# A change to a kernel

A Trainium2 kernel in raw Bass. Each change is traced through the code before it is run; then its result is given, and at the end why.

## The inputs

From the reference program:

~~~python
D_MODEL = 2048
BATCH = 1
SEQ = 512
DEPTH = 2
D_FOURIER = D_MODEL // 4
FOURIER_GROUP = 128
N_FOURIER_GROUPS = D_FOURIER // FOURIER_GROUP
D_DIFF = D_MODEL // 2
DIFF_HEAD_DIM = 128
DIFF_HALF_DIM = DIFF_HEAD_DIM // 2
N_DIFF_HEADS = D_DIFF // DIFF_HEAD_DIM
D_GMLP = D_MODEL - D_FOURIER - D_DIFF
GMLP_GROUP = 128
N_GMLP_GROUPS = D_GMLP // GMLP_GROUP
CHUNK = 128
SPLIT_SIZES = (D_FOURIER, D_FOURIER, D_DIFF, D_DIFF, D_DIFF, D_DIFF, D_GMLP, D_GMLP, D_GMLP)
D_IN = sum(SPLIT_SIZES)
N_BUCKETS = 32
MAX_DISTANCE = 128
Q_BLOCK = 128
EPS = 1e-6
kernel_name = "hybrid_fourier_diffattn_sgu_encoder"
_drawn_inputs = setup_inputs
def setup_inputs(seed: int = 0) -> dict:
    key = jax.random.key(seed)
    ks = jax.random.split(key, 13)
    nrm = jax.random.normal
    x = nrm(ks[0], (BATCH, SEQ, D_MODEL), jnp.float32)
    w_in = nrm(ks[1], (DEPTH, D_MODEL, D_IN), jnp.float32) * D_MODEL ** -0.5
    pre_gain = 1.0 + 0.02 * nrm(ks[2], (DEPTH, D_MODEL), jnp.float32)
    post_gain = 1.0 + 0.02 * nrm(ks[3], (DEPTH, D_MODEL), jnp.float32)
    w_fourier = nrm(ks[4], (DEPTH, D_FOURIER, D_FOURIER), jnp.float32) * D_FOURIER ** -0.5
    lambda_qk = 0.1 * nrm(ks[5], (DEPTH, 4, DIFF_HALF_DIM), jnp.float32)
    diff_out_gain = 1.0 + 0.02 * nrm(ks[6], (DEPTH, D_DIFF), jnp.float32)
    sg_v_gain = 1.0 + 0.02 * nrm(ks[7], (DEPTH, D_GMLP), jnp.float32)
    w_spatial = nrm(ks[8], (DEPTH, N_GMLP_GROUPS, CHUNK, CHUNK), jnp.float32) * CHUNK ** -0.5
    b_spatial = 1.0 + 0.02 * nrm(ks[9], (DEPTH, N_GMLP_GROUPS, CHUNK), jnp.float32)
    w_out = nrm(ks[10], (DEPTH, D_MODEL, D_MODEL), jnp.float32) * D_MODEL ** -0.5
    rel_bias = 0.5 * nrm(ks[11], (N_BUCKETS, N_DIFF_HEADS), jnp.float32)
    return {"x": x, "w_in": w_in, "pre_gain": pre_gain, "post_gain": post_gain,
            "w_fourier": w_fourier, "lambda_qk": lambda_qk, "diff_out_gain": diff_out_gain,
            "sg_v_gain": sg_v_gain, "w_spatial": w_spatial, "b_spatial": b_spatial,
            "w_out": w_out, "rel_bias": rel_bias}
def setup_inputs(seed=0):
    import zlib
    import numpy as np
    out = dict(_drawn_inputs(seed))
    spreads = {}
    factors = {}
    for name, (base, spread) in spreads.items():
        noise = np.random.default_rng([zlib.crc32(name.encode()), seed]).standard_normal(out[name].shape)
        drawn = base * np.exp(spread * noise) if base else spread * noise
        out[name] = __import__('jax').numpy.asarray(drawn.astype(out[name].dtype))
    for name, factor in factors.items():
        out[name] = (out[name] * factor).astype(out[name].dtype)
    return out
~~~

## The kernel

This version passes the check below. Parts that the changes do not touch are left out, as marked.

~~~python
import math
from contextlib import ExitStack
import concourse.bass as bass
from concourse import mybir
ALU = mybir.AluOpType
ACT = mybir.ActivationFunctionType
AX = mybir.AxisListType
F32 = mybir.dt.float32
F32R = mybir.dt.float32r
P = 128
PIECES = 16
RING = 4
RAW = 2
PIECE = 512
def hybrid_encoder(nc, x, w_in, pre_gain, post_gain, w_fourier, lambda_qk, diff_out_gain,
                   sg_v_gain, w_spatial, b_spatial, w_out, rel_bias,
                   dft_pos, dft_chan, bucket_hot, identity, out):
    _, S, D = x.shape
    DEPTH, _, D_IN = w_in.shape
    DF = w_fourier.shape[1]
    DA = diff_out_gain.shape[1]
    DG = sg_v_gain.shape[1]
    NB, H = rel_bias.shape
    NT = S // P
    KT = D // P
    NG = DF // P
    HALF = P // 2
    NK = S // 2 + 2
    WIN = 2 * S - P
    EPS = 1e-6
    SLABS = D_IN // 512 + D // 512
    WPL = SLABS * PIECES
    assert (S, D, D_IN, DF, DA, DG, H) == (512, 2048, 6656, 512, 1024, 512, 8)
    FIRST_OUT = D_IN // 512
    S_CG, S_U, S_V = 2 + H, 3 + H, 4 + H
    COL = dict(a_in=0, a_gate=DF, q=2 * DF, k=2 * DF + DA, v=2 * DF + 2 * DA, b_gate=2 * DF + 3 * DA,
               u=2 * DF + 4 * DA, v_sg=2 * DF + 4 * DA + DG, c_gate=2 * DF + 4 * DA + 2 * DG)
    lambda_init = [0.8 - 0.6 * math.exp(-0.3 * l) for l in range(DEPTH)]
    bias_rows = nc.dram_tensor("bias_rows", [H, 2 * S], F32).ap()
    bias_tiles = nc.dram_tensor("bias_tiles", [H, P, WIN], F32).ap()
    with ExitStack() as ctx:
        at = [(nc.sbuf_base + 31) // 32 * 32]
        def place(name, shape, dt=F32, over=None):
            size = 4
            for n in shape[1:]:
                size *= n
            offset = at[0] if over is None else over
            if over is None:
                at[0] += (size + 31) // 32 * 32
                assert at[0] <= nc.sbuf_usable_end, name
            return nc.alloc_sbuf_tensor_at(name, shape, dt, offset=offset)
        KB = 1024
        ht_at = at[0]
# ... lines 54 to 73 left out
        out_gain = place("out_gain", [P, DEPTH, H])
        neg_lam = place("neg_lam", [P, 1])
        init = place("init", [P, DEPTH])
        keep = place("keep", [P, DEPTH])
        gates = place("gates", [P, NG, S])
# ... lines 79 to 89 left out
        o_sb = place("o_sb", [P, NT, P])
        bias_tile = place("bias_tile", [P, WIN])
        stats = place("stats", [P, 144])
        assert at[0] <= nc.sbuf_usable_end
# ... lines 94 to 102 left out
        sq_junk = place("sq_junk", [P, D], over=wk)
        hot_sb = place("hot_sb", [NB, 2 * S], over=wk + 16 * KB)
        rel_sb = place("rel_sb", [NB, H], over=wk + 20 * KB)
        rows_sb = place("rows_sb", [H, 2 * S], over=wk + 8 * KB)
        lq_sb = place("lq_sb", [P, 4, HALF], over=wk + 12 * KB)
        lp_sb = place("lp_sb", [P, 2, HALF], over=wk + 14 * KB)
        xss, xms, xrt, xr = (stats[:, i:i + 4] for i in (0, 4, 8, 12))
        yss = stats[:, 16:32].rearrange("p (o t) -> p o t", o=4)
# ... lines 111 to 117 left out
        oss, oms, ort, ofac = (stats[:, i:i + 4] for i in (104, 108, 112, 116))
        lam_s, lam_e = stats[:, 120:122], stats[:, 122:124]
        bank = [ctx.enter_context(nc.psum_tensor(f"bank{i}", [P, 512], F32)) for i in range(8)]
        def sem(name):
            return ctx.enter_context(nc.semaphore(name))
        hot_in = sem("hot_in")
        consts_in = sem("consts_in")
        lq_in = sem("lq_in")
        gains_in = sem("gains_in")
        rows_ps = sem("rows_ps")
        rows_up = sem("rows_up")
        rows_out = sem("rows_out")
        tiles_out = sem("tiles_out")
        lam_step = sem("lam_step")
        lam_exp = sem("lam_exp")
        init_set = sem("init_set")
        x_ready = [sem(f"x_ready{t}") for t in range(NT)]
# ... lines 135 to 144 left out
        w_hi = sem("w_hi")
        w_lo = sem("w_lo")
        w_used = sem("w_used")
        dft_in = sem("dft_in")
# ... lines 149 to 178 left out
        on = sem("on")
# ... lines 180 to 189 left out
        vg_up = sem("vg_up")
        vn = sem("vn")
        v_rt = sem("v_rt")
        mixed = sem("mixed")
        yc = sem("yc")
        yc_hi = sem("yc_hi")
        y_ps = sem("y_ps")
        y_sq = sem("y_sq")
        y_up = sem("y_up")
        res_in = sem("res_in")
        yn = sem("yn")
        y_rt = sem("y_rt")
        block = ctx.enter_context(nc.Block())
        def piece(l, s, i):
            return l * WPL + (s * PIECES + i + 2)
        def layer_start(l):
            return l * WPL + 1
        def tile(l, s, j):
            return piece(l, s, 4 * j + 3)
        def slab(l, s):
            return piece(l, s, PIECES - 1)
        w_in_v = w_in.rearrange("l (k p) n -> l p k n", p=P)
        w_out_v = w_out.rearrange("l (k p) n -> l p k n", p=P)
        x_v = x.rearrange("a (t p) d -> p (a t) d", p=P)
        out_v = out.rearrange("a (t p) d -> p (a t) d", p=P)
        def layer_of(ap, l):
            return ap[bass.ds(l, 1)]
        @block.sync
        def _(sp):
            for t in range(NT):
                sp.dma_start(x_new[:, t, :], x_v[:, t, :]).then_inc(x_ready[t], 16)
            def chunk(l, s, c, src, width):
                n = s * 4 + c
                if isinstance(s, int) and n < RAW:
                    sp.wait_ge(w_lo, layer_start(l))
                else:
                    sp.wait_ge(w_lo, layer_start(l) + 4 * (n - 1))
                sp.dma_start(raw[:, c % 2, :].rearrange("p (k n) -> p k n", n=width),
                             src).then_inc(raw_in[c % 2], 16)
            def wide(l, s, w, col):
                for c in range(4):
                    chunk(l, s, c, layer_of(w, l)[0, :, 4 * c:4 * c + 4, col:col + 512], 512)
            def tall(l, s, cols):
                for c in range(4):
                    chunk(l, s, c, layer_of(w_in_v, l)[0, :, :, bass.ds(cols[c], P)], P)
            with sp.Fori(0, DEPTH) as l:
                wide(l, 0, w_in_v, COL["a_in"])
                tall(l, 1, [COL["a_gate"] + j * P for j in range(4)])
                with sp.Fori(0, H) as h:
                    tall(l, h + 2, [h * P + COL[n] for n in ("q", "k", "v", "b_gate")])
                tall(l, S_CG, [COL["c_gate"] + j * P for j in range(4)])
                tall(l, S_U, [COL["u"] + j * P for j in range(4)])
                wide(l, S_V, w_in_v, COL["v_sg"])
                for o in range(4):
                    wide(l, FIRST_OUT + o, w_out_v, o * 512)
        @block.gpsimd
        def _(pool):
            pool.memset(k_lo[HALF:P, :, :].bitcast(F32), 0.0).then_inc(k_zero, 1)
            pool.dma_start(pre_bc[:, :], pre_gain[0].partition_broadcast(P)).then_inc(pre_in, 16)
            pool.dma_start(sg_gain[:, :, :], sg_v_gain.rearrange("l (g p) -> p l g", p=P),
                           allow_slow_non_contiguous=True).then_inc(gains_in, 16)
            pool.dma_start(out_gain[:, :, :], diff_out_gain.rearrange("l (h p) -> p l h", p=P),
                           allow_slow_non_contiguous=True).then_inc(gains_in, 16)
            pool.wait_ge(rows_up, 2)
            pool.dma_start(bias_rows, rows_sb[:, :]).then_inc(rows_out, 16)
            pool.wait_ge(rows_out, 16)
            pool.wait_ge(w_lo, 1 + PIECES // 2)
            pool.dma_start(bias_tiles, bass.AP(tensor=bias_rows.tensor, offset=P - 1,
                                               ap=[[2 * S, H], [-1, P], [1, WIN]])).then_inc(tiles_out, 16)
            with pool.Fori(0, DEPTH) as l:
                pool.wait_ge(hT_ps, l * 16 + 16)
                pool.dma_start(wf_sb[:, :, :], layer_of(w_fourier, l)[0].rearrange("(g p) n -> p g n", p=P)).then_inc(wf_in, 16)
                pool.dma_start(dft_sb[:, :, :], dft_pos).then_inc(dft_in, 16)
                pool.dma_start(lq_sb[:, :, :].rearrange("p a b -> p (a b)"),
                               layer_of(lambda_qk, l)[0].rearrange("a b -> (a b)").partition_broadcast(P)).then_inc(lq_in, 16)
                pool.wait_ge(tiles_out, 16)
                pool.dma_start(bias_tile[:, :], bias_tiles[0]).then_inc(bias_in, 16)
                with pool.Fori(1, H) as h:
                    pool.wait_ge(smax, l * 8 * H + h * 8)
                    pool.dma_start(bias_tile[:, :], bias_tiles[bass.ds(h, 1)][0]).then_inc(bias_in, 16)
                pool.wait_ge(yb, (l + 1) * (2 * H))
                pool.wait_ge(yb_hi, (l + 1) * H)
                pool.dma_start(ws_sb[:, :, :], layer_of(w_spatial, l)[0].rearrange("g p q -> p g q")).then_inc(ws_in, 16)
                pool.dma_start(bs_sb[:, :, :].rearrange("p g q -> p (g q)"),
                               layer_of(b_spatial, l)[0].rearrange("g q -> (g q)").partition_broadcast(P)).then_inc(bs_in, 16)
                pool.dma_start(pre_bc[:, :], layer_of(pre_gain, (l + 1) % DEPTH)[0].partition_broadcast(P)).then_inc(pre_in, 16)
        @block.tensor
        def _(pe):
            def split_product(o, st_hi, st_lo, mv_hi, mv_lo, first, last):
                pe.matmul(o, st_hi, mv_hi, start=first, stop=False)
                pe.matmul(o, st_hi, mv_lo, start=False, stop=False)
                return pe.matmul(o, st_lo, mv_hi, start=False, stop=last)
            def to_channels(l, s, free, hook):
                for i in range(PIECES):
                    j, r = i // 4, i % RING
                    o = bank[4 + j % 2][:, :].rearrange("p (t n) -> p t n", t=NT)
                    if i % 4 == 0:
                        for sm, v in free(j):
                            pe.wait_ge(sm, v)
                    pe.wait_ge(w_lo, piece(l, s, i))
                    for kk in range(4):
                        k = 4 * (i % 4) + kk
                        a, b = kk * P, (kk + 1) * P
                        mm = split_product(o, w_hi_sb[:, r, a:b], w_lo_sb[:, r, a:b],
                                           hT_hi[:, :, k * P:(k + 1) * P], hT_lo[:, :, k * P:(k + 1) * P],
# ... lines 295 to 297 left out
            def to_tokens(l, s, banks, stand_hi, stand_lo, free, hook, tile_first=(), start=None, done=None):
                for sm, v in free:
                    pe.wait_ge(sm, v)
                for c in range(4):
# ... lines 302 to 304 left out
                    for i, t in order:
# ... lines 306 to 308 left out
                        if t == 0:
                            pe.wait_ge(w_lo, piece(l, s, i))
                        mm = split_product(bank[banks + t][:, :], stand_hi(i, t), stand_lo(i, t),
                                           w_hi_sb[:, r, :], w_lo_sb[:, r, :], i == 0, i == KT - 1)
# ... lines 313 to 317 left out
            def h_hi(i, t):
                return hT_hi[:, t, i * P:(i + 1) * P]
            def h_lo(i, t):
                return hT_lo[:, t, i * P:(i + 1) * P]
            def y_hi(i, t):
                return yT_hi[:, i, t * P:(t + 1) * P]
            def y_lo(i, t):
                return yT_lo[:, i, t * P:(t + 1) * P]
            pe.sem_inc(w_used, 1)
            pe.wait_ge(hot_in, 2 * 16)
            for c in range(2):
                pe.matmul(bank[c][0:H, :], rel_sb[:, :], hot_sb[:, c * S:(c + 1) * S],
                          start=True, stop=True).then_inc(rows_ps, 1)
            def turn_difference(l, h, b):
                if b == 0:
                    pe.wait_ge(v_up, l * H + h + 1)
                else:
                    pe.wait_ge(wT_up, l * 4 * H + h * 4 + b)
                pe.wait_ge(wst, l * 12 * H + h * 12 + 3 * b + 3)
                for k in range(NT):
                    mm = pe.transpose(bank[6][:, k * P:(k + 1) * P], e0[:, b, k * P:(k + 1) * P], ident[:, :])
                mm.then_inc(wT_ps, 1)
            def attend(l, h, b):
                pe.wait_ge(wT_up, l * 4 * H + h * 4 + b + 1)
                for k in range(NT):
                    mm = pe.matmul(bank[7][:, b * P:(b + 1) * P], wT[:, b % 2, k, :], v_tok[:, k, :],
                                   start=(k == 0), stop=(k == NT - 1))
                if b == NT - 1:
                    mm.then_inc(u_ps, 1)
            def turn_output(l, h):
                pe.wait_ge(on, l * 8 * H + h * 8 + 8)
                for b in range(NT):
                    mm = pe.transpose(bank[6][:, b * P:(b + 1) * P], o_sb[:, b, :], ident[:, :])
                mm.then_inc(oT_ps, 1)
# ... lines 352 to 365 left out
            def tail(l, h, i):
                if 1 <= i <= 4:
                    attend(l, h, i - 1)
                if i < 4:
                    turn_difference(l, h, i)
                if i == 8:
                    turn_output(l, h)
            def head(l, h, first):
                def hook(i):
                    if not first:
                        tail(l, h - 1, i)
                    if i in (9, 10, 12, 13):
                        score(l, h, (9, 10, 12, 13).index(i))
                    if i == 14:
                        pe.wait_ge(vT_up, l * H + h + 1)
                        if not first:
                            pe.wait_ge(yb, l * 2 * H + 2 * h - 1)
                        for t in range(NT):
                            mm = pe.transpose(bank[6][:, t * P:(t + 1) * P], vT[:, t * P:(t + 1) * P], ident[:, :])
                        mm.then_inc(v_ps, 1)
# ... lines 386 to 392 left out
                def turn_x(t):
                    pe.wait_ge(x_st, l * 12 + 3 * t + 3)
                    for g in range(4):
                        if t > 0:
                            pe.wait_ge(lo_done, l * 16 + 4 * t + g - 3)
                        for k in range(4):
                            kk = 4 * g + k
                            mm = pe.transpose(bank[4 + g][:, k * P:(k + 1) * P],
                                              h_sb[:, t, kk * P:(kk + 1) * P], ident[:, :])
                        mm.then_inc(hT_ps, 1)
                def next_tile(t):
                    if t + 1 < NT:
                        turn_x(t + 1)
                    pe.wait_ge(lo_done, l * 16 + 4 * t + 4)
# ... lines 407 to 422 left out
                def channel_dft(g):
                    pe.wait_ge(V_cos, l * 4 + g + 1)
                    pe.wait_ge(V_sin, l * 4 + g + 1)
                    if g >= 2:
                        pe.wait_ge(Y_up, l * 4 + g - 1)
                    for c in range(2):
                        mm = pe.matmul(bank[6 + g % 2][:, :], chan[:, c, :], V_sb[:, c, g, :],
                                       start=(c == 0), stop=(c == 1))
                    mm.then_inc(f2, 1)
                def fourier_out(m):
                    if m == 0:
                        pe.wait_ge(wf_in, (l + 1) * 16)
                        pe.wait_ge(Y_up, l * 4 + 4)
                    for g in range(NG):
                        mm = pe.matmul(bank[m][:, :], wf_sb[:, g, m * P:(m + 1) * P], Y_sb[:, g, :],
                                       start=(g == 0), stop=(g == NG - 1))
                    mm.then_inc(f3, 1)
                def hook(i):
                    if i in (1, 3, 5, 7):
                        position_dft(i // 2)
                    if 8 <= i < 12:
                        channel_dft(i - 8)
                    if 12 <= i < 16:
                        fourier_out(i - 12)
# ... lines 447 to 453 left out
                def turn_spatial(i):
                    if i == 1:
                        pe.wait_ge(ws_in, (l + 1) * 16)
                        pe.wait_ge(yb, (l + 1) * 2 * H)
                        for g in range(NG):
                            mm = pe.transpose(bank[6][:, g * P:(g + 1) * P], ws_sb[:, g, :], ident[:, :])
                        mm.then_inc(ws_ps, 1)
# ... lines 461 to 463 left out
                def mix(i):
                    if not 4 <= i < 8:
                        return
                    g = i - 4
                    pe.wait_ge(vn, l * 11 + 11)
                    pe.wait_ge(ws_up, l + 1)
                    for t in range(NT):
                        mm = pe.matmul(bank[g][:, t * P:(t + 1) * P], vg_sb[:, t, g * P:(g + 1) * P],
                                       wsT_sb[:, g, :], start=True, stop=True)
                    mm.then_inc(mixed, 1)
                def out_hook(i):
                    mix(i)
                    if i == 11:
                        pe.wait_ge(yc, l * 12 + 12)
                        pe.wait_ge(yc_hi, l * 4 + 4)
# ... lines 479 to 481 left out
                for o in range(1, 4):
                    free = [(yc, l * 12 + 12)] if o == 1 else [(y_up, l * 16 + 4 * (o - 1))]
                    to_tokens(l, FIRST_OUT + o, 4 * (1 - o % 2), y_hi, y_lo, free, lambda i: None,
                              tile_first=(3,) if o == 3 else (), done=y_ps if o == 3 else None)
        @block.scalar
        def _(act):
            def hi(l, s, i):
                c = i // 4
                act.wait_ge(raw_in[c % 2], (l * (2 * SLABS) + s * 2 + c // 2 + 1) * 16)
                if isinstance(s, int) and s == 0 and i < RING:
                    act.wait_ge(w_used, layer_start(l))
                else:
                    act.wait_ge(w_used, piece(l, s, i - RING))
                act.activation(w_hi_sb[:, i % RING, :], raw[:, c % 2, (i % 4) * PIECE:(i % 4 + 1) * PIECE],
                               ACT.Copy).then_inc(w_hi, 1)
            def ahead(l, s, i):
                if i + RING < PIECES:
                    hi(l, s, i + RING)
                elif not (isinstance(s, int) and s == SLABS - 1):
                    hi(l, s + 1, i + RING - PIECES)
            def square(l, o, t):
                if o == 3 and t < NT - 1:
                    act.wait_ge(y_ps, l * (NT - 1) + t + 1)
                else:
                    act.wait_ge(w_used, slab(l, FIRST_OUT + o))
                if o or t:
                    act.wait_ge(y_sq, l * 16 + 4 * o + t)
                act.activation(y_junk[:, :], bank[4 * (1 - o % 2) + t][:, :], ACT.Square,
                               accum_out=yss[:, o, t:t + 1]).then_inc(y_sq, 1)
            act.dma_start(rel_sb[:, :], rel_bias).then_inc(hot_in, 16)
            act.dma_start(hot_sb[:, :], bucket_hot).then_inc(hot_in, 16)
            act.dma_start(ident[:, :], identity).then_inc(consts_in, 16)
            act.dma_start(chan[:, :, :], dft_chan).then_inc(consts_in, 16)
            act.sem_inc(w_hi, 1)
            def tail(l, h, i):
                if i < 4:
                    act.wait_ge(wT_ps, l * 4 * H + h * 4 + i + 1)
                    act.activation(wT[:, i % 2, :, :].rearrange("p k n -> p (k n)"), bank[6][:, :],
                                   ACT.Copy).then_inc(wT_up, 1)
                if i == 4:
                    act.wait_ge(u_ps, l * H + h + 1)
                    act.activation(o_sb[:, :, :].rearrange("p b n -> p (b n)"), bank[7][:, :],
                                   ACT.Copy).then_inc(u_up, 1)
                if i == 5:
                    act.wait_ge(on, l * 8 * H + h * 8 + 5)
                    act.activation(ort, oms, ACT.Sqrt).then_inc(o_rt, 1)
                if i == 8:
                    act.wait_ge(yb, l * 2 * H + 2 * h + 1)
                    act.activation(yT_hi[:, bass.ds(h + NG, 1), :], gate[:, :].rearrange("p (a n) -> p a n", a=1),
                                   ACT.Copy).then_inc(yb_hi, 1)
            def head(l, h, first):
                for i in range(PIECES):
                    if not first:
                        tail(l, h - 1, i)
                    if i == 5:
                        act.wait_ge(w_used, tile(l, h + 2, 0))
                        for c in range(2):
                            up = act.activation(q_st[0:HALF, c, :], bank[4][c * HALF:(c + 1) * HALF, :],
                                                ACT.Copy, scale=HALF ** -0.5)
                        up.then_inc(q_up, 1)
                    if i == 7:
# ... lines 543 to 548 left out
                    if i in (9, 10, 12, 13):
                        b = (9, 10, 12, 13).index(i)
                        act.wait_ge(smax, l * 8 * H + h * 8 + 2 * b + 2)
                        for c in range(2):
                            e = e0[:, b, :] if c == 0 else e1[:, b % 2, :]
                            act.activation(e, e, ACT.Exp, bias=npeak[:, b, c:c + 1],
                                           accum_out=esum[:, b, c:c + 1]).then_inc(probs, 1)
                    if i == 15:
                        act.wait_ge(w_used, tile(l, h + 2, 3))
                        if not first:
                            act.wait_ge(yb, l * 2 * H + 2 * h)
                        act.activation(gate[:, :], bank[5][:, :], ACT.Silu).then_inc(bg, 1)
                    ahead(l, h + 2, i)
            with act.Fori(0, DEPTH) as l:
                def norm(t):
                    act.wait_ge(x_ready[t], (l + 1) * 16)
                    act.dma_start(out_v[:, t, :], x_new[:, t, :]).then_inc(stored, 16)
                    act.activation(sq_junk[:, :], x_new[:, t, :], ACT.Square,
                                   accum_out=xss[:, t:t + 1]).then_inc(x_sq, 1)
                    act.wait_ge(x_st, l * 12 + 3 * t + 1)
                    act.activation(xrt[:, t:t + 1], xms[:, t:t + 1], ACT.Sqrt).then_inc(x_rt, 1)
                norm(0)
                for t in range(NT):
                    if t + 1 < NT:
                        norm(t + 1)
                    for g in range(4):
                        act.wait_ge(hT_ps, l * 16 + 4 * t + g + 1)
                        act.activation(hT_hi[:, t, g * 512:(g + 1) * 512], bank[4 + g][:, :],
                                       ACT.Copy).then_inc(hi_done, 1)
                    if t == 0:
                        for i in range(RING):
                            hi(l, 0, i)
                for i in range(PIECES):
                    if i == 5:
                        act.wait_ge(lam_step, l * 3 + 2)
                        act.activation(lam_e, lam_s, ACT.Exp).then_inc(lam_exp, 1)
                    if i == 15:
                        act.wait_ge(stored, (l + 1) * 64)
                        for t in range(2):
                            act.wait_ge(w_used, slab(l, 0))
                            act.activation(X_sb[:, t, :], bank[t][:, :], ACT.Copy).then_inc(X_act, 1)
                    ahead(l, 0, i)
                for i in range(PIECES):
                    if i in (1, 3, 5, 7):
                        g = i // 2
                        act.wait_ge(f1, l * 4 + g + 1)
                        b = bank[2 * (g % 2)]
                        act.activation(V_sb[:, 0, g, 0:S // 2 + 1], b[:, 0:S // 2 + 1], ACT.Copy)
                        act.activation(V_sb[:, 0, g, S // 2 + 1:S], b[:, S // 2 - 1:0:-1],
                                       ACT.Copy).then_inc(V_cos, 1)
                    if 8 <= i < 12:
                        g = i - 8
                        act.wait_ge(f2, l * 4 + g + 1)
                        act.activation(Y_sb[:, g, :], bank[6 + g % 2][:, :], ACT.Copy).then_inc(Y_up, 1)
                    if i % 4 == 3:
                        j = i // 4
                        act.wait_ge(w_used, tile(l, 1, j))
                        act.activation(gates[:, j, :], bank[4 + j % 2][:, :], ACT.Silu).then_inc(ag, 1)
                    if i >= 12:
                        m = i - 12
                        act.wait_ge(ya, l * 8 + 2 * m + 1)
                        act.activation(yT_hi[:, m, :], gates[:, m, :], ACT.Copy).then_inc(ya_hi, 1)
                    ahead(l, 1, i)
                head(l, 0, True)
                with act.Fori(1, H) as h:
                    head(l, h, False)
                for i in range(PIECES):
                    tail(l, H - 1, i)
                    if i % 4 == 3:
                        j = i // 4
                        act.wait_ge(w_used, tile(l, S_CG, j))
                        act.activation(gates[:, j, :], bank[4 + j % 2][:, :], ACT.Silu).then_inc(cg, 1)
                    ahead(l, S_CG, i)
                for i in range(PIECES):
                    if i == 1:
                        act.wait_ge(ws_ps, l + 1)
                        act.activation(wsT_sb[:, :, :].rearrange("p g n -> p (g n)"), bank[6][:, :],
                                       ACT.Copy).then_inc(ws_up, 1)
                    ahead(l, S_U, i)
                for i in range(PIECES):
                    if i == 15:
                        for t in range(NT):
# ... lines 631 to 635 left out
                for o in range(4):
                    for i in range(PIECES):
                        if o == 0 and i == 2:
                            act.wait_ge(vn, l * 11 + 9)
# ... lines 640 to 656 left out
        def _(dve):
            def lo(l, s, i):
                dve.wait_ge(w_hi, piece(l, s, i))
                dve.tensor_tensor(w_lo_sb[:, i % RING, :],
                                  raw[:, (i // 4) % 2, (i % 4) * PIECE:(i % 4 + 1) * PIECE],
                                  w_hi_sb[:, i % RING, :].bitcast(F32), ALU.subtract).then_inc(w_lo, 1)
            def ahead(l, s, i):
                if i + RING < PIECES:
                    lo(l, s, i + RING)
                elif not (isinstance(s, int) and s == SLABS - 1):
                    lo(l, s + 1, i + RING - PIECES)
            dve.sem_inc(w_lo, 1)
            for l in range(DEPTH):
                dve.memset(keep[:, l:l + 1], 1.0 - lambda_init[l])
                dve.memset(init[:, l:l + 1], lambda_init[l]).then_inc(init_set, 1)
            for c in range(2):
                dve.wait_ge(rows_ps, c + 1)
                dve.tensor_copy(rows_sb[:, c * S:(c + 1) * S], bank[c][0:H, :]).then_inc(rows_up, 1)
            dve.wait_ge(init_set, DEPTH)
            def tail(l, h, i):
                r0 = rsum[:, :, 0]
                if i == 4:
                    n = l * 8 * H + h * 8
                    dve.wait_ge(u_up, l * H + h + 1)
                    dve.tensor_tensor(vT[:, :], o_sb[:, :, :].rearrange("p b n -> p (b n)"),
                                      o_sb[:, :, :].rearrange("p b n -> p (b n)"), ALU.mult).then_inc(on, 1)
                    dve.wait_ge(on, n + 1)
                    dve.tensor_reduce(oss, vT[:, :].rearrange("p (b n) -> p b n", b=NT), AX.X, ALU.add).then_inc(on, 1)
                    dve.wait_ge(on, n + 2)
                    dve.scalar_tensor_tensor(out=oms, in0=oss, scalar=1.0 / P, in1=r0,
                                             op0=ALU.mult, op1=ALU.mult).then_inc(on, 1)
                    dve.wait_ge(on, n + 3)
                    dve.tensor_tensor(oms, oms, r0, ALU.mult).then_inc(on, 1)
                    dve.wait_ge(on, n + 4)
                    dve.tensor_scalar(oms, oms, EPS, None, ALU.add).then_inc(on, 1)
                if i == 5:
                    n = l * 8 * H + h * 8
                    dve.wait_ge(o_rt, l * H + h + 1)
                    dve.reciprocal(ofac, ort).then_inc(on, 1)
                    dve.wait_ge(on, n + 6)
                    dve.scalar_tensor_tensor(out=ofac, in0=ofac, scalar=keep[:, bass.ds(l, 1)], in1=r0,
                                             op0=ALU.mult, op1=ALU.mult).then_inc(on, 1)
                    dve.wait_ge(on, n + 7)
                    dve.tensor_tensor(o_sb[:, :, :], o_sb[:, :, :],
                                      ofac.unsqueeze(2).to_broadcast([P, NT, P]), ALU.mult).then_inc(on, 1)
                if i == 8:
                    dve.wait_ge(oT_ps, l * H + h + 1)
                    dve.wait_ge(bg, l * H + h + 1)
                    dve.scalar_tensor_tensor(out=gate[:, :], in0=bank[6][:, :],
                                             scalar=out_gain[:, bass.ds(l, 1), bass.ds(h, 1)].rearrange("p a b -> p (a b)"),
                                             in1=gate[:, :], op0=ALU.mult, op1=ALU.mult).then_inc(yb, 1)
                    dve.wait_ge(yb_hi, l * H + h + 1)
                    dve.tensor_tensor(yT_lo[:, bass.ds(h + NG, 1), :].rearrange("p a n -> p (a n)"), gate[:, :],
                                      yT_hi[:, bass.ds(h + NG, 1), :].rearrange("p a n -> p (a n)").bitcast(F32),
                                      ALU.subtract).then_inc(yb, 1)
            def score(l, h, b):
                if b == 0:
# ... lines 714 to 717 left out
                for c in range(2):
                    e = e0[:, b, :] if c == 0 else e1[:, b % 2, :]
                    mx = dve.tensor_tensor_reduce(out=e, in0=bank[2 * (b % 2) + c][:, :],
                                                  in1=bias_tile[:, first:first + S], scale=1.0, scalar=-3.0e38,
                                                  op0=ALU.add, op1=ALU.max, accum_out=peak[:, b, c:c + 1])
                mx.then_inc(smax, 1)
                dve.wait_ge(smax, l * 8 * H + h * 8 + 2 * b + 1)
                dve.tensor_scalar(npeak[:, b, :], peak[:, b, :], -1.0, None, ALU.mult).then_inc(smax, 1)
            def difference(l, h, b):
                n = l * 12 * H + h * 12 + 3 * b
                dve.wait_ge(probs, l * 8 * H + h * 8 + 2 * b + 2)
                dve.reciprocal(rsum[:, b, :], esum[:, b, :]).then_inc(wst, 1)
                dve.wait_ge(wst, n + 1)
                dve.scalar_tensor_tensor(out=ncoef[:, b:b + 1], in0=esum[:, b, 0:1],
                                         scalar=neg_lam[:, 0:1], in1=rsum[:, b, 1:2],
                                         op0=ALU.mult, op1=ALU.mult).then_inc(wst, 1)
                dve.wait_ge(wst, n + 2)
                dve.scalar_tensor_tensor(out=e0[:, b, :], in0=e1[:, b % 2, :], scalar=ncoef[:, b:b + 1],
                                         in1=e0[:, b, :], op0=ALU.mult, op1=ALU.add).then_inc(wst, 1)
            def head(l, h, first):
                for i in range(PIECES):
                    if not first:
                        tail(l, h - 1, i)
                    if i == 5:
                        dve.wait_ge(q_up, l * H + h + 1)
                        for c in range(2):
                            low = dve.scalar_tensor_tensor(
                                out=q_st[HALF:P, c, :], in0=bank[4][c * HALF:(c + 1) * HALF, :], scalar=HALF ** -0.5,
                                in1=q_st[0:HALF, c, :].bitcast(F32), op0=ALU.mult, op1=ALU.subtract)
                        low.then_inc(q_both, 1)
                    if i == 7:
                        dve.wait_ge(k_up, l * H + h + 1)
                        for c in range(2):
                            low = dve.tensor_tensor(k_lo[0:HALF, c, :], bank[5][c * HALF:(c + 1) * HALF, :],
                                                    k_hi[0:HALF, c, :].bitcast(F32), ALU.subtract)
                        low.then_inc(k_both, 1)
                    if i in (9, 10, 12, 13):
# ... lines 755 to 760 left out
                    if i == 14:
                        dve.wait_ge(v_ps, l * H + h + 1)
                        dve.tensor_copy(v_tok[:, :, :].rearrange("p t n -> p (t n)"), bank[6][:, :]).then_inc(v_up, 1)
                    ahead(l, h + 2, i)
            with dve.Fori(0, DEPTH) as l:
                def normed(t):
                    dve.wait_ge(x_sq, l * 4 + t + 1)
                    dve.tensor_scalar(xms[:, t:t + 1], xss[:, t:t + 1], 1.0 / D, EPS, ALU.mult, ALU.add).then_inc(x_st, 1)
                    dve.wait_ge(x_rt, l * 4 + t + 1)
                    dve.reciprocal(xr[:, t:t + 1], xrt[:, t:t + 1]).then_inc(x_st, 1)
                    dve.wait_ge(x_st, l * 12 + 3 * t + 2)
                    if t == 0:
                        dve.wait_ge(pre_in, (l + 1) * 16)
                    dve.scalar_tensor_tensor(out=h_sb[:, t, :], in0=x_new[:, t, :], scalar=xr[:, t:t + 1],
                                             in1=pre_bc[:, :], op0=ALU.mult, op1=ALU.mult).then_inc(x_st, 1)
                normed(0)
                for t in range(NT):
                    if t + 1 < NT:
                        normed(t + 1)
                    for g in range(4):
                        dve.wait_ge(hi_done, l * 16 + 4 * t + g + 1)
                        dve.tensor_tensor(hT_lo[:, t, g * 512:(g + 1) * 512], bank[4 + g][:, :],
                                          hT_hi[:, t, g * 512:(g + 1) * 512].bitcast(F32),
                                          ALU.subtract).then_inc(lo_done, 1)
                    if t == 0:
                        for i in range(RING):
                            lo(l, 0, i)
                dve.wait_ge(gains_in, 2 * 16)
                for i in range(PIECES):
                    if i == 5:
                        dve.wait_ge(lq_in, (l + 1) * 16)
                        for c in range(2):
                            dve.tensor_tensor_reduce(out=lp_sb[:, c, :], in0=lq_sb[:, 2 * c, :], in1=lq_sb[:, 2 * c + 1, :],
                                                     scale=1.0, scalar=0.0, op0=ALU.mult, op1=ALU.add,
                                                     accum_out=lam_s[:, c:c + 1]).then_inc(lam_step, 1)
                    if i == 6:
                        dve.wait_ge(lam_exp, l + 1)
                        dve.tensor_tensor(neg_lam[:, :], lam_e[:, 1:2], lam_e[:, 0:1], ALU.subtract).then_inc(lam_step, 1)
                    if i == 7:
                        dve.wait_ge(lam_step, l * 3 + 3)
                        dve.tensor_tensor(neg_lam[:, :], neg_lam[:, :],
                                          init[:, bass.ds(l, 1)], ALU.subtract)
                    if i == 15:
                        dve.wait_ge(w_used, slab(l, 0))
                        dve.wait_ge(stored, (l + 1) * 64)
                        for t in range(2, 4):
                            dve.tensor_copy(X_sb[:, t, :], bank[t][:, :]).then_inc(X_dve, 1)
                    ahead(l, 0, i)
                for i in range(PIECES):
                    if i in (1, 3, 5, 7):
                        g = i // 2
                        b = bank[2 * (g % 2) + 1]
                        dve.wait_ge(f1, l * 4 + g + 1)
                        dve.tensor_copy(V_sb[:, 1, g, 0:S // 2 + 1], b[:, 0:S // 2 + 1])
                        dve.tensor_scalar(V_sb[:, 1, g, S // 2 + 1:S], b[:, S // 2 - 1:0:-1], -1.0, None,
                                          ALU.mult).then_inc(V_sin, 1)
                    if i >= 12:
                        m = i - 12
                        dve.wait_ge(f3, l * 4 + m + 1)
                        dve.wait_ge(ag, l * 4 + m + 1)
                        dve.tensor_tensor(gates[:, m, :], bank[m][:, :], gates[:, m, :], ALU.mult).then_inc(ya, 1)
                        dve.wait_ge(ya_hi, l * 4 + m + 1)
                        dve.tensor_tensor(yT_lo[:, m, :], gates[:, m, :], yT_hi[:, m, :].bitcast(F32),
                                          ALU.subtract).then_inc(ya, 1)
                    ahead(l, 1, i)
                head(l, 0, True)
                with dve.Fori(1, H) as h:
                    head(l, h, False)
                for i in range(PIECES):
                    tail(l, H - 1, i)
                    ahead(l, S_CG, i)
                for i in range(PIECES):
                    if i % 4 == 3:
                        j = i // 4
                        dve.wait_ge(w_used, tile(l, S_U, j))
                        dve.wait_ge(cg, l * 4 + j + 1)
                        dve.tensor_tensor(gates[:, j, :], bank[4 + j % 2][:, :], gates[:, j, :], ALU.mult).then_inc(ucg, 1)
                    ahead(l, S_U, i)
                for i in range(PIECES):
                    ahead(l, S_V, i)
                def v_square(t):
                    n = l * 11 + 2 * t
                    dve.wait_ge(vg_up, l * 4 + t + 1)
                    if t == 0:
                        dve.wait_ge(ws_up, l + 1)
                    else:
                        dve.wait_ge(vn, n)
                    dve.tensor_tensor(sg_tmp[:, :], vg_sb[:, t, :], vg_sb[:, t, :], ALU.mult).then_inc(vn, 1)
                    dve.wait_ge(vn, n + 1)
                    dve.tensor_reduce(vss[:, 4 * t:4 * t + 4], sg_tmp[:, :].rearrange("p (g n) -> p g n", g=NG),
                                      AX.X, ALU.add).then_inc(vn, 1)
                def v_norm():
                    n = l * 11
                    dve.wait_ge(vn, n + 8)
                    dve.tensor_scalar(vss, vss, 1.0 / P, EPS, ALU.mult, ALU.add).then_inc(vn, 1)
                    dve.wait_ge(v_rt, l + 1)
                    dve.reciprocal(vss, vrt).then_inc(vn, 1)
                    dve.wait_ge(vn, n + 10)
                    v = vg_sb[:, :, :].rearrange("p t (g n) -> p (t g) n", g=NG)
                    dve.tensor_tensor(v, v, vss.unsqueeze(2).to_broadcast([P, NT * NG, P]), ALU.mult).then_inc(vn, 1)
                def gated_mix(g):
                    n = l * 12 + 3 * g
# ... lines 863 to 867 left out
                    dve.scalar_tensor_tensor(
                        out=sg_tmp[:, :].rearrange("p (t n) -> p t n", t=NT),
                        in0=bank[g][:, :].rearrange("p (t n) -> p t n", t=NT),
                        scalar=sg_gain[:, bass.ds(l, 1), g].rearrange("p a -> p a"),
                        in1=bs_sb[:, g, :].unsqueeze(1).to_broadcast([P, NT, P]),
                        op0=ALU.mult, op1=ALU.add).then_inc(yc, 1)
                    dve.wait_ge(yc, n + 1)
                    dve.tensor_tensor(gates[:, g, :], sg_tmp[:, :], gates[:, g, :], ALU.mult).then_inc(yc, 1)
                    dve.wait_ge(yc_hi, l * 4 + g + 1)
                    dve.tensor_tensor(yT_lo[:, KT - NG + g, :], gates[:, g, :],
                                      yT_hi[:, KT - NG + g, :].bitcast(F32), ALU.subtract).then_inc(yc, 1)
                def out_tile(o, t):
                    dve.wait_ge(y_sq, l * 16 + 4 * o + t + 1)
                    if o == 0 and t == 0:
                        dve.wait_ge(post_in, (l + 1) * 16)
                    dve.tensor_tensor(y_sb[:, t, o * 512:(o + 1) * 512], bank[4 * (1 - o % 2) + t][:, :],
                                      post_bc[:, o * 512:(o + 1) * 512], ALU.mult).then_inc(y_up, 1)
                for o in range(4):
                    for i in range(PIECES):
                        if o == 0 and i < 2:
                            v_square(2 * i)
# ... lines 889 to 896 left out
                for t in range(NT):
                    n = l * 12 + 3 * t
                    out_tile(3, t)
                    dve.tensor_reduce(ysum[:, t:t + 1], yss[:, :, t], AX.X, ALU.add).then_inc(yn, 1)
                    dve.wait_ge(yn, n + 1)
                    dve.tensor_scalar(yms[:, t:t + 1], ysum[:, t:t + 1], 1.0 / D, EPS, ALU.mult, ALU.add).then_inc(yn, 1)
                    dve.wait_ge(y_rt, l * 4 + t + 1)
                    dve.reciprocal(yr[:, t:t + 1], yrt[:, t:t + 1]).then_inc(yn, 1)
# ... lines 905 to 910 left out
                    dve.scalar_tensor_tensor(out=x_new[:, t, :], in0=y_sb[:, t, :], scalar=yr[:, t:t + 1],
                                             in1=x_res[:, t, :], op0=ALU.mult, op1=ALU.add).then_inc(x_ready[t], 16)
def tables(S, C, NB, max_distance):
    import numpy as np
    NK = S // 2 + 2
# ... lines 916 to 919 left out
    turn = (c[:, None] * c[None, :]) % C * (2 * np.pi / C)
    scale = 1.0 / np.sqrt(S * C)
    chan = np.stack([np.cos(turn) * scale, -np.sin(turn) * scale], 1)
    half, exact = NB // 2, NB // 4
    assert (half, exact, max_distance) == (16, 8, 128)
# ... lines 925 to 931 left out
    return {"dft_pos": np.ascontiguousarray(pos, f), "dft_chan": np.ascontiguousarray(chan, f),
            "bucket_hot": hot, "identity": np.eye(C, dtype=f)}
def kernel(**inputs):
    import numpy as np
    import concourse.bacc as bacc
    from concourse.bass_utils import run_bass_kernel_spmd as run
    names = ["x", "w_in", "pre_gain", "post_gain", "w_fourier", "lambda_qk", "diff_out_gain", "sg_v_gain",
             "w_spatial", "b_spatial", "w_out", "rel_bias"]
    S, C = inputs["x"].shape[1], inputs["w_spatial"].shape[-1]
    host = {n: np.ascontiguousarray(inputs[n]) for n in names}
    host.update(tables(S, C, inputs["rel_bias"].shape[0], 128))
    nc = bacc.Bacc("TRN2", target_bir_lowering=False, num_devices=1)
    args = {n: nc.dram_tensor(f"{n}_dram", a.shape, mybir.dt.from_np(a.dtype), kind="ExternalInput").ap()
            for n, a in host.items()}
    out = nc.dram_tensor("out_dram", host["x"].shape, mybir.dt.from_np(host["x"].dtype), kind="ExternalOutput").ap()
# ... lines 947 to 950 left out
~~~

## The check

Each version is built for the chip and then run in the instruction-level simulator with its race detector on. The run must end, and the outputs must be finite and agree with the reference within bounds. A version can fail by a data race, a semaphore race, a deadlock, NaN or inf, wrong values, a read of memory that it has not written, or a refusal by the build. The simulator fills memory that was never written with NaN and refuses most reads of bytes that still belong to an earlier tile.

## Change 1, to the kernel above

~~~diff
--- before.py
+++ after.py
@@ -216,6 +216,8 @@
             return ap[bass.ds(l, 1)]
         @block.sync
         def _(sp):
+            sp.dma_start(rel_sb[:, :], rel_bias).then_inc(hot_in, 16)
+            sp.dma_start(hot_sb[:, :], bucket_hot).then_inc(hot_in, 16)
             for t in range(NT):
                 sp.dma_start(x_new[:, t, :], x_v[:, t, :]).then_inc(x_ready[t], 16)
             def chunk(l, s, c, src, width):
@@ -253,16 +255,17 @@
             pool.wait_ge(rows_up, 2)
             pool.dma_start(bias_rows, rows_sb[:, :]).then_inc(rows_out, 16)
             pool.wait_ge(rows_out, 16)
-            pool.wait_ge(w_lo, 1 + PIECES // 2)
-            pool.dma_start(bias_tiles, bass.AP(tensor=bias_rows.tensor, offset=P - 1,
-                                               ap=[[2 * S, H], [-1, P], [1, WIN]])).then_inc(tiles_out, 16)
+            for h in range(0, H, 2):
+                pool.wait_ge(w_lo, piece(0, 0, 4 + h))
+                pool.dma_start(bias_tiles[h:h + 2], bass.AP(tensor=bias_rows.tensor, offset=h * 2 * S + P - 1,
+                                                            ap=[[2 * S, 2], [-1, P], [1, WIN]])).then_inc(tiles_out, 16)
             with pool.Fori(0, DEPTH) as l:
                 pool.wait_ge(hT_ps, l * 16 + 16)
                 pool.dma_start(wf_sb[:, :, :], layer_of(w_fourier, l)[0].rearrange("(g p) n -> p g n", p=P)).then_inc(wf_in, 16)
                 pool.dma_start(dft_sb[:, :, :], dft_pos).then_inc(dft_in, 16)
                 pool.dma_start(lq_sb[:, :, :].rearrange("p a b -> p (a b)"),
                                layer_of(lambda_qk, l)[0].rearrange("a b -> (a b)").partition_broadcast(P)).then_inc(lq_in, 16)
-                pool.wait_ge(tiles_out, 16)
+                pool.wait_ge(tiles_out, H // 2 * 16)
                 pool.dma_start(bias_tile[:, :], bias_tiles[0]).then_inc(bias_in, 16)
                 with pool.Fori(1, H) as h:
                     pool.wait_ge(smax, l * 8 * H + h * 8)
@@ -508,8 +511,6 @@
                     act.wait_ge(y_sq, l * 16 + 4 * o + t)
                 act.activation(y_junk[:, :], bank[4 * (1 - o % 2) + t][:, :], ACT.Square,
                                accum_out=yss[:, o, t:t + 1]).then_inc(y_sq, 1)
-            act.dma_start(rel_sb[:, :], rel_bias).then_inc(hot_in, 16)
-            act.dma_start(hot_sb[:, :], bucket_hot).then_inc(hot_in, 16)
             act.dma_start(ident[:, :], identity).then_inc(consts_in, 16)
             act.dma_start(chan[:, :, :], dft_chan).then_inc(consts_in, 16)
             act.sem_inc(w_hi, 1)
@@ -579,9 +580,6 @@
                         for i in range(RING):
                             hi(l, 0, i)
                 for i in range(PIECES):
-                    if i == 5:
-                        act.wait_ge(lam_step, l * 3 + 2)
-                        act.activation(lam_e, lam_s, ACT.Exp).then_inc(lam_exp, 1)
                     if i == 15:
                         act.wait_ge(stored, (l + 1) * 64)
                         for t in range(2):
@@ -596,6 +594,9 @@
                         act.activation(V_sb[:, 0, g, 0:S // 2 + 1], b[:, 0:S // 2 + 1], ACT.Copy)
                         act.activation(V_sb[:, 0, g, S // 2 + 1:S], b[:, S // 2 - 1:0:-1],
                                        ACT.Copy).then_inc(V_cos, 1)
+                    if i == 10:
+                        act.wait_ge(lam_step, l * 3 + 2)
+                        act.activation(lam_e, lam_s, ACT.Exp).then_inc(lam_exp, 1)
                     if 8 <= i < 12:
                         g = i - 8
                         act.wait_ge(f2, l * 4 + g + 1)
@@ -787,19 +788,6 @@
                             lo(l, 0, i)
                 dve.wait_ge(gains_in, 2 * 16)
                 for i in range(PIECES):
-                    if i == 5:
-                        dve.wait_ge(lq_in, (l + 1) * 16)
-                        for c in range(2):
-                            dve.tensor_tensor_reduce(out=lp_sb[:, c, :], in0=lq_sb[:, 2 * c, :], in1=lq_sb[:, 2 * c + 1, :],
-                                                     scale=1.0, scalar=0.0, op0=ALU.mult, op1=ALU.add,
-                                                     accum_out=lam_s[:, c:c + 1]).then_inc(lam_step, 1)
-                    if i == 6:
-                        dve.wait_ge(lam_exp, l + 1)
-                        dve.tensor_tensor(neg_lam[:, :], lam_e[:, 1:2], lam_e[:, 0:1], ALU.subtract).then_inc(lam_step, 1)
-                    if i == 7:
-                        dve.wait_ge(lam_step, l * 3 + 3)
-                        dve.tensor_tensor(neg_lam[:, :], neg_lam[:, :],
-                                          init[:, bass.ds(l, 1)], ALU.subtract)
                     if i == 15:
                         dve.wait_ge(w_used, slab(l, 0))
                         dve.wait_ge(stored, (l + 1) * 64)
@@ -807,6 +795,19 @@
                             dve.tensor_copy(X_sb[:, t, :], bank[t][:, :]).then_inc(X_dve, 1)
                     ahead(l, 0, i)
                 for i in range(PIECES):
+                    if i == 9:
+                        dve.wait_ge(lq_in, (l + 1) * 16)
+                        for c in range(2):
+                            dve.tensor_tensor_reduce(out=lp_sb[:, c, :], in0=lq_sb[:, 2 * c, :], in1=lq_sb[:, 2 * c + 1, :],
+                                                     scale=1.0, scalar=0.0, op0=ALU.mult, op1=ALU.add,
+                                                     accum_out=lam_s[:, c:c + 1]).then_inc(lam_step, 1)
+                    if i == 10:
+                        dve.wait_ge(lam_exp, l + 1)
+                        dve.tensor_tensor(neg_lam[:, :], lam_e[:, 1:2], lam_e[:, 0:1], ALU.subtract).then_inc(lam_step, 1)
+                    if i == 11:
+                        dve.wait_ge(lam_step, l * 3 + 3)
+                        dve.tensor_tensor(neg_lam[:, :], neg_lam[:, :],
+                                          init[:, bass.ds(l, 1)], ALU.subtract)
                     if i in (1, 3, 5, 7):
                         g = i // 2
                         b = bank[2 * (g % 2) + 1]
~~~

### Trace

1. The hunks, in order.
 - `sp`: gains two loads, `rel_sb` and `hot_sb`, each adding 16 to `hot_in`, ahead of the `x_new` loads.
 - `pool`: one `bias_tiles` DMA becomes four (h = 0, 2, 4, 6), each behind a `w_lo` wait; the `tiles_out` wait goes from 16 to `H // 2 * 16`.
 - `act` start: loses the same two loads.
 - `act`, slab 0 and slab 1 loops: the `lam_e` Exp moves from slab 0, i == 5 to slab 1, i == 10.
 - `dve`, slab 0 and slab 1 loops: the lambda blocks at 5, 6, 7 of slab 0 move to 9, 10, 11 of slab 1. They touch `lq_sb`, `lp_sb`, `lam_s`, `lam_e`, `neg_lam`, `init`, `lq_in`, `lam_step`, `lam_exp`.

2. The moved loads. The only printed reader is the tensor engine: `pe.wait_ge(hot_in, 2 * 16)`. Two DMAs add 16 each, so 32 is the whole count and no partial value can meet it. The Trainium skill's DMA page says that only the full increment means all data has landed, and 32 is both full increments. The new lines are first on the SP queue with no wait ahead of them, so they cannot be held up by `w_lo`. `ident` and `chan` keep `consts_in` on the scalar engine. No count is orphaned.

3. The `bias_tiles` split: addresses. For h = 0 the source offset is 0 + 127, with steps [1024, 2], [-1, 128], [1, 896]. Lowest element: 127 - 127 = 0. Highest in the first row: 127 + 895 = 1022, below 1024. For h = 6 the offset is 6 * 1024 + 127 = 6271. The lowest is 6144, and the highest is 6271 + 1024 + 895 = 8190, inside 8 * 1024 = 8192. The destination `bias_tiles[6:8]` is [2, 128, 896], the same shape as the source. The four destinations are disjoint and together cover all 8 heads. The values are those of the old single access pattern. Before the loop, `pool.wait_ge(rows_out, 16)` covers the write of `bias_rows`.

4. The `bias_tiles` split: the counts. The full `tiles_out` sum is 4 * 16 = 64, and the wait is 8 // 2 * 16 = 64. Several DMAs share one semaphore, but the only wait is for the total, so it cannot pass early. In layer 1 the wait is already met and nothing adds to it again. The reads of `bias_tiles[0]` and of `bias_tiles[h]` follow that wait on the same queue.

5. Can the new `w_lo` waits hang? `piece(0, 0, 4 + h)` is 4 + h + 2: 6, 8, 10, 12. `w_lo` starts at 1 from `dve.sem_inc`, and piece i brings it to i + 2. The last wait, 12, is therefore piece 10, which the vector engine does in `ahead(l, 0, 6)`. In the old place, DVE at i == 5 of slab 0 waited `lq_in`. That DMA is issued by pool after the `bias_tiles` waits, and at i == 5 only pieces up to 8 have been split (`w_lo` = 10). Had the lambda block stayed there, the wait for 12 would have closed a cycle. After the move, slab 0 on DVE has no wait on `lq_in`; its printed waits are `gains_in`, `w_hi`, `w_used` and `stored`. `gains_in` is fed by DMAs issued before any pool wait, and the `pre_in` DMA for layer 0 likewise.

6. Does anything else that piece 10 needs come from pool after those waits? Piece 10 needs `w_hi` from ACT, which needs `w_used` for piece 6 and the raw chunk. SP needs `w_lo` at `layer_start + 4 * (n - 1)`; for chunk 2 that is 5, which is piece 3. None of these comes from pool. ACT's slab 0 has lost its `lam_step` wait, so it does not depend on `lq_in` either. Lines of `to_tokens` are left out; the diff leaves them alone. Pool thus reaches 12, then `hT_ps` 16, which PE gives before slab 0. `wf_in`, `dft_in` and `lq_in` follow.

7. Deadlock at the new lambda place, layer 0. DVE in slab 1 finishes `ahead(l, 1, 8)` (piece 12, `w_hi` from ACT's own i = 8). At i = 9 it waits `lq_in` 16 and its two reduces bring `lam_step` to 2. ACT at i = 9 first waits f2 for g = 1: PE's `channel_dft(1)` wants `V_cos` and `V_sin` 2, which both engines gave at i = 3. ACT then does piece 13. At i = 10 ACT waits `lam_step` 2, satisfied by DVE's i = 9, which does not need ACT's i = 10. DVE does piece 13 (ACT's i = 9), then waits `lam_exp` 1 at i = 10, given by ACT's Exp. Next `lam_step` = 3, and i = 11 waits 3. There is no cycle; ACT's `f2` wait for g = 2 follows the Exp and needs `Y_up` 1, already given.

8. Layer 1: ACT waits 1 * 3 + 2 = 5, DVE `lam_exp` 2, then `lam_step` 6. `lam_s` is rewritten after DVE has already waited `lam_exp` 1, so the old Exp has read it. `lam_e` is rewritten after ACT sees 5, which needs the layer 0 subtract (the third increment). `lam_step` has increments from one engine only, so no wait can be met by a stray one.

9. Does `neg_lam` arrive before its first reader? The last subtract at i == 11 has no increment. The reader is `difference`, called from `head` after slab 1. The Trainium skill's vector page warns that a same-engine read right behind a write can be stale, and that a wait or one intervening op removes this. Between them, i = 12 to 15 hold the `ya` products; DVE waits `ya_hi`, which ACT gives only after `ya`, a later DVE instruction on a strict FIFO queue. Many more ops and waits follow before `difference`, so the read is covered.

10. Has the longer life of `lq_sb` met another tenant of its bytes? `lq_sb` is at `wk` + 12 KiB (1 KiB) and `lp_sb` at `wk` + 14 KiB (512 B). `sq_junk` ends at 8 KiB, `rows_sb` at 12 KiB, `hot_sb` starts at 16 KiB: none overlaps. Among the writes new in the interval are those of `X_sb`, `V_sb` and, on ACT, early `Y_sb`. Their placements are among the lines left out. The printed evidence: ACT and DVE wait `stored` before `X_sb`, which guards reads of `x_new`, so `X_sb` appears to lie over `x_new`. `X_sb` 8, `V_sb` 16 and `Y_sb` 8 KiB sum to the 32 KiB of `x_new`. That fits but does not prove it. Attention writes in `head` come after ACT has waited `lam_step` 2, so both reads of `lq_sb` are done.

11. Weighing. Addresses and totals of the split DMAs agree, and the later `w_lo` thresholds are reconciled by moving the lambda block. The riskiest access is the late read of `lq_sb` at slab 1, i == 9. The line that bounds it toward attention is `act.wait_ge(lam_step, l * 3 + 2)`; toward the Fourier buffers it rests on a placement that is not printed. No printed line leads to a failure, so the forecast is a pass, with the hidden placement as the remaining doubt (a race or wrong values).

Verdict before the run: it passes the check (chance of passing: 83 in 100).

### Result

The version passed the check.

## Why change 1 passed

A near version was refused by the build:

~~~text
ValueError: I-481: neuron-cc cannot compile the DMA traced at kernel.py:260. Its source access pattern on bias_rows is [[-1, 128], [1, 896]] ([step, count] in elements, after Bass reshaped it to match the other side), starting at element 127. Dim 0 has a step of -1, and only a later dim may step backwards through DRAM. Issue one DMA for each step of dim 0, or copy in forward order and reorder afterwards (a matmul with a flipped identity reverses the partitions of finite values).
  line 949, in kernel: r = run(nc, [{f"{n}_dram": a for n, a in host.items()}], core_ids=[0])
~~~

From that version to this one:

~~~diff
--- before.py
+++ after.py
@@ -256,8 +256,8 @@
             pool.dma_start(bias_rows, rows_sb[:, :]).then_inc(rows_out, 16)
             pool.wait_ge(rows_out, 16)
-            for h in range(H):
-                pool.wait_ge(w_lo, piece(0, 0, 2 * h + 2))
-                pool.dma_start(bias_tiles[h], bass.AP(tensor=bias_rows.tensor, offset=h * 2 * S + P - 1,
-                                                      ap=[[-1, P], [1, WIN]])).then_inc(tiles_out, 16)
+            for h in range(0, H, 2):
+                pool.wait_ge(w_lo, piece(0, 0, 4 + h))
+                pool.dma_start(bias_tiles[h:h + 2], bass.AP(tensor=bias_rows.tensor, offset=h * 2 * S + P - 1,
+                                                            ap=[[2 * S, 2], [-1, P], [1, WIN]])).then_inc(tiles_out, 16)
             with pool.Fori(0, DEPTH) as l:
                 pool.wait_ge(hT_ps, l * 16 + 16)
@@ -266,5 +266,5 @@
                 pool.dma_start(lq_sb[:, :, :].rearrange("p a b -> p (a b)"),
                                layer_of(lambda_qk, l)[0].rearrange("a b -> (a b)").partition_broadcast(P)).then_inc(lq_in, 16)
-                pool.wait_ge(tiles_out, H * 16)
+                pool.wait_ge(tiles_out, H // 2 * 16)
                 pool.dma_start(bias_tile[:, :], bias_tiles[0]).then_inc(bias_in, 16)
                 with pool.Fori(1, H) as h:
@@ -581,7 +581,4 @@
                             hi(l, 0, i)
                 for i in range(PIECES):
-                    if i == 5:
-                        act.wait_ge(lam_step, l * 3 + 2)
-                        act.activation(lam_e, lam_s, ACT.Exp).then_inc(lam_exp, 1)
                     if i == 15:
                         act.wait_ge(stored, (l + 1) * 64)
@@ -598,4 +595,7 @@
                         act.activation(V_sb[:, 0, g, S // 2 + 1:S], b[:, S // 2 - 1:0:-1],
                                        ACT.Copy).then_inc(V_cos, 1)
+                    if i == 10:
+                        act.wait_ge(lam_step, l * 3 + 2)
+                        act.activation(lam_e, lam_s, ACT.Exp).then_inc(lam_exp, 1)
                     if 8 <= i < 12:
                         g = i - 8
@@ -789,17 +789,4 @@
                 dve.wait_ge(gains_in, 2 * 16)
                 for i in range(PIECES):
-                    if i == 5:
-                        dve.wait_ge(lq_in, (l + 1) * 16)
-                        for c in range(2):
-                            dve.tensor_tensor_reduce(out=lp_sb[:, c, :], in0=lq_sb[:, 2 * c, :], in1=lq_sb[:, 2 * c + 1, :],
-                                                     scale=1.0, scalar=0.0, op0=ALU.mult, op1=ALU.add,
-                                                     accum_out=lam_s[:, c:c + 1]).then_inc(lam_step, 1)
-                    if i == 6:
-                        dve.wait_ge(lam_exp, l + 1)
-                        dve.tensor_tensor(neg_lam[:, :], lam_e[:, 1:2], lam_e[:, 0:1], ALU.subtract).then_inc(lam_step, 1)
-                    if i == 7:
-                        dve.wait_ge(lam_step, l * 3 + 3)
-                        dve.tensor_tensor(neg_lam[:, :], neg_lam[:, :],
-                                          init[:, bass.ds(l, 1)], ALU.subtract)
                     if i == 15:
                         dve.wait_ge(w_used, slab(l, 0))
@@ -809,4 +796,17 @@
                     ahead(l, 0, i)
                 for i in range(PIECES):
+                    if i == 9:
+                        dve.wait_ge(lq_in, (l + 1) * 16)
+                        for c in range(2):
+                            dve.tensor_tensor_reduce(out=lp_sb[:, c, :], in0=lq_sb[:, 2 * c, :], in1=lq_sb[:, 2 * c + 1, :],
+                                                     scale=1.0, scalar=0.0, op0=ALU.mult, op1=ALU.add,
+                                                     accum_out=lam_s[:, c:c + 1]).then_inc(lam_step, 1)
+                    if i == 10:
+                        dve.wait_ge(lam_exp, l + 1)
+                        dve.tensor_tensor(neg_lam[:, :], lam_e[:, 1:2], lam_e[:, 0:1], ALU.subtract).then_inc(lam_step, 1)
+                    if i == 11:
+                        dve.wait_ge(lam_step, l * 3 + 3)
+                        dve.tensor_tensor(neg_lam[:, :], neg_lam[:, :],
+                                          init[:, bass.ds(l, 1)], ALU.subtract)
                     if i in (1, 3, 5, 7):
                         g = i // 2
~~~

The split of the `bias_tiles` DMA is where the change could most easily have broken. Each row needs a backward walk: partition p of head h starts at element h * 1024 + 127 - p. The near version issued one DMA per head with `ap=[[-1, P], [1, WIN]]`, so the step of -1 stood in dim 0 of a DRAM source. The build refused it: the message names `[[-1, 128], [1, 896]]` starting at 127, which is h = 0, and states the rule that only a later dim may step backwards through DRAM. That rule comes from the message; no skill page gives it.

The passing version takes heads in pairs: `ap=[[2 * S, 2], [-1, P], [1, WIN]]`. Dim 0 steps +1024 with count 2, and the -1 is a later dim, as in the old whole-H pattern.

The second risk is a cycle. The last threshold is `piece(0, 0, 10)` = 12, ahead of the `lq_in` DMA on the pool queue. With the lambda block at slab 0, i == 5, DVE would wait for `lq_in` with `w_lo` at 10. Moving it to slab 1, i == 9 removes that. The near version still had it in slab 0, and its last threshold was piece 16, but the build stopped before any run (the hang is not run).

On a chip. No chip run of this version is shown, and a pass in the simulator leaves that open.

The trace in hindsight. The forecast was right. Steps 5 to 7 close the cycle that the later thresholds would have made, and steps 3 and 4 close addresses and totals. Step 3 checks bounds and shapes but does not ask whether the new pattern's dim order is legal, which is the rule the near version broke; the trace therefore covers the real risks only in part.
Step 10 is a guess from left-out placements; the simulator pass settles that doubt for the simulated run.
Recounted without fault: 6, 8, 10, 12; 64; 8190; 5 and 6 in layer 1. Step 6's claim that PE gives `hT_ps` 16 before slab 0 rests on left-out lines. The printed `next_tile`, which turns tile t + 1 and then waits for tile t, suggests that the turns may fall inside slab 0.

To carry over. When a DMA that walks DRAM backwards is split, check that each piece, after Bass has reshaped it to match the other side, keeps a forward outer dim before the backward one. When its waits are also moved later, check that no consumer they hold up stands before the piece they wait for.
